# A change to a kernel

A Trainium2 kernel in raw Bass. Each change is traced through the code before it is run; then its result is given, and at the end why.

## The inputs

From the reference program:

~~~python
D_MODEL = 1024
BATCH = 1
SEQ = 128
DEPTH = 2
DEC_BATCH = 1
DEC_SEQ = 256
PAST_LEN = 128
GRID_W = 64
MIX_W = D_MODEL
NA_HEADS = 8
NA_HD = MIX_W // 2 // NA_HEADS
NA_W = NA_HEADS * NA_HD
NA_KH = 8
NA_KW = 16
NA_QCB = 16
NA_KCB = 32
CTX_QBLK = 128
GDN_HEADS = 4
GDN_DK = MIX_W // 2 // GDN_HEADS
GDN_DV = GDN_DK
GDN_W = GDN_HEADS * GDN_DV
CONV_K = 5
GDN_CHUNK = 64
ROPE_BASE = 10000.0
N_GROUPS = 4
EXP_PER_GROUP = 4
N_EXPERTS = N_GROUPS * EXP_PER_GROUP
TOP_K = 2
EXPERT_FF = D_MODEL // 2
EPS = 1e-6
N_IN = 3 * NA_W + 4 * GDN_W + 4 * GDN_HEADS
SPLITS = (NA_W, 2 * NA_W, 3 * NA_W, 3 * NA_W + 3 * GDN_W, 3 * NA_W + 4 * GDN_W, 3 * NA_W + 4 * GDN_W + 2 * GDN_HEADS)
kernel_name = "hybrid_na_gdn_hmoe_diffusion_step"
F32 = jnp.float32
~~~

The reference program's inputs, by name, type and shape:

~~~text
x_prompt: float32 [1, 128, 1024]
x_sample: float32 [1, 256, 1024]
c: float32 [1, 1024]
cache_k: float32 [1, 2, 128, 8, 64]
cache_v: float32 [1, 2, 128, 8, 64]
state_ssm: float32 [1, 2, 2, 4, 128, 128]
c_ctx: float32 [1024]
ada_w: float32 [2, 1024, 6144]
ada_b: float32 [2, 6144]
norm1_g: float32 [2, 1024]
norm2_g: float32 [2, 1024]
w_in: float32 [2, 1024, 3600]
w_out: float32 [2, 1024, 1024]
na_qn_g: float32 [2, 64]
na_kn_g: float32 [2, 64]
na_rpb: float32 [2, 8, 15, 31]
gdn_conv_w: float32 [2, 5, 1536]
gdn_a_log: float32 [2, 2, 4]
gdn_dt_bias: float32 [2, 2, 4]
gdn_norm_g: float32 [2, 128]
moe_w_rg: float32 [2, 1024, 4]
moe_b_rg: float32 [2, 4]
moe_w_re: float32 [2, 1024, 16]
moe_b_re: float32 [2, 16]
moe_w1: float32 [2, 16, 1024, 512]
moe_w3: float32 [2, 16, 1024, 512]
moe_w2: float32 [2, 16, 512, 1024]
~~~

## The kernel

This version passes the check below. Parts that the changes do not touch are left out, as marked.

~~~python
from contextlib import ExitStack
import concourse.bass as bass
import numpy as np
from concourse import mybir
ALU = mybir.AluOpType
ACT = mybir.ActivationFunctionType
F32 = mybir.dt.float32
BF16 = mybir.dt.bfloat16
I32 = mybir.dt.int32
U32 = mybir.dt.uint32
AX = mybir.AxisListType.X
P = 128
D = 1024
KC = D // P
CTX, LAT, PAST = 128, 256, 128
TOK = CTX + LAT
TILES = TOK // P
STREAM = [0, 1, 1]
DEPTH = 2
HEADS, HD = 8, 64
GRID_W, ROWS, NA_KW = 64, LAT // 64, 16
RPB_H, RPB_W = 15, 31
GH, GD = 4, 128
CONV = 5
N_IN = 3600
BA = 4 * GH
EXPERTS, GROUPS, PER = 16, 4, 4
EPS = 1e-6
BIG = 1.0e30
SLAB = 4096
N_ADA, N_WIN, N_OUT = 12, 7, 2
EARLY = 4
PRE_SLOTS = 5
# ... lines 34 to 40 stand in the diff
LAST = (BATCHES - 1) * P
STORED = [(BATCHES - b) // 2 for b in range(2)]
STEPS = [(0, 0, 4), (0, 4, 4)] + [(t, h, 2) for t in (1, 2) for h in range(0, HEADS, 2)]
N_STEPS = len(STEPS)
POINTS = 2 * N_STEPS + 2
RULE_AT = 4
SHARE = 4
BLOCK = 32
BLOCKS = P // BLOCK
MATS = TILES * GH
N_FIRST, N_SMALL = DEPTH + 2, 2 * DEPTH + 5
BIAS_ROWS = ROWS + 2
N_SCRAP = 1040
ARENA = 20992
def constants():
    t = np.arange(P)
    parts = {
        "ident": np.eye(P),
        "one": np.ones((P, 1)),
        "le": t[:, None] <= t[None, :],
        "ge": t[:, None] >= t[None, :],
        "gt": t[:, None] > t[None, :],
        "lt": t[:, None] < t[None, :],
    }
    half = GD // 2
    freq = (10000.0 ** (-np.arange(0, half, 2, dtype=np.float32) / np.float32(half))).astype(np.float32)
    tok = np.arange(LAT)
    cos, sin = np.zeros((P, 2, 2, 32), np.float32), np.zeros((P, 2, 2, 32), np.float32)
    for tile in range(2):
        for axis, pos in enumerate((tok // GRID_W, tok % GRID_W)):
            ang = pos[tile * P:(tile + 1) * P].astype(np.float32)[:, None] * freq
# ... lines 72 to 79 left out
    parts["first"] = np.broadcast_to(EXPERTS * 1.0 - np.arange(EXPERTS), (P, EXPERTS))
    parts["row0"] = np.broadcast_to(np.arange(EXPERTS) * 1.0, (P, EXPERTS))
    parts["slot"] = np.broadcast_to(t.astype(np.float64), (P, P))
# ... lines 83 to 98 left out
        out.append(first + [("win", l, j) for j in WIN_ORDER] + ada + [("wout", l, j) for j in range(N_OUT)])
    return out
def mixing_plan(slabs):
    products, rows_at, cols_at = [[[] for _ in range(POINTS)] for _ in range(3)]
    first, last = 2, POINTS - 3
    for i, s in enumerate(slabs):
        point = first + (2 * i + 1) * (last - first) // (2 * len(slabs))
        products[point].append(s)
        if i % SHARE == SHARE - 1:
            rows_at[point + 1].append(s)
            cols_at[point + 2].append(s)
    return list(zip(products, rows_at, cols_at))
def strips(s):
    return [divmod(QUAD * s + u, UNITS) for u in range(QUAD)]
def quad_experts(s):
    return sorted({r for r, _ in strips(s)})
def expert_plan():
    last = {r: max(s for s in range(UNITS) if r in quad_experts(s)) for r in range(QUAD)}
    phases = []
    for n in range(BATCHES + 1):
        if n < BATCHES:
            phases += [("a", n), ("b", n)]
        if n:
            phases.append(("y", n - 1))
    needed, given_back = [], []
    for what, n in phases:
        q, s = divmod(n, UNITS)
        for r in quad_experts(s):
            slab = (QUAD * q + r, "aby".index(what))
            if slab not in needed:
# ... lines 129 to 142 stand in the diff
        turn[slab] = held[place[slab]]
    return phases, loads, place, turn, held
class Counts:
    def __init__(self):
        self.seen = {}
    def __call__(self, sem, more=1):
        self.seen[sem.name] = self.seen.get(sem.name, 0) + more
        return self.seen[sem.name]
def over(ap, n):
    return ap.unsqueeze(2).broadcast_to([ap.shape[0], ap.shape[1], n])
def jobs_of(step):
    _, h0, n = STEPS[step]
    return [(2 * step + i, range(h0 + i, h0 + n, 2)) for i in range(2)]
N_SCORES = 2 * N_STEPS
def heads(ap, n):
    return ap.unsqueeze(1).broadcast_to([ap.shape[0], n, ap.shape[1]])
def chunk(step, d):
    return (0, 1 + d, 2 - d)[step]
def flat(a):
    return a.rearrange("p h n -> p (h n)")
def program(nc, x_prompt, x_sample, c, cache_k, cache_v, state_ssm, c_ctx, ada_w, ada_b, norm1_g,
            norm2_g, w_in, w_out, na_qn_g, na_kn_g, na_rpb, gdn_conv_w, gdn_a_log, gdn_dt_bias,
# ... lines 165 to 170 stand in the diff
            return ctx.enter_context(nc.sbuf_tensor(name, shape, dt))
        def sem(name):
            return ctx.enter_context(nc.semaphore(name))
        bank = [ctx.enter_context(nc.psum_tensor(f"bank{i}", [P, 512], F32)) for i in range(8)]
        tok_dram = nc.dram_tensor("tok_dram", [TOK, D], F32, kind="Internal").ap()
        raw_dram = nc.dram_tensor("raw_dram", [2, BLOCKS * MATS, BLOCK * BLOCK], F32, kind="Internal").ap()
        inv_dram = nc.dram_tensor("inv_dram", [2, 2, BLOCKS * MATS, BLOCK * BLOCK], F32, kind="Internal").ap()
        expert_dram = nc.dram_tensor("expert_dram", [(1 + OVER) * EXPERTS * CAP, D], F32, kind="Internal").ap()
        const = sb("const", list(tables.shape))
        ring = sb("ring", [P, PRE_SLOTS, SLAB])
        x = sb("x", [P, TILES, D])
        hT = sb("hT", [P, KC, TOK])
        cols = sb("cols", [P, 3, P])
        silu_c = sb("silu_c", [P, 16])
        silu_w = sb("silu_w", [P, KC, 32 + 2 * (SHARE - 1)])
        mods = sb("mod", [P, DEPTH, 48, 2])
        mrow = sb("mrow", [P, 2, 512])
        w_ba = sb("w_ba", [P, DEPTH, KC, BA])
        w_rt = sb("w_rt", [P, DEPTH, KC, GROUPS + EXPERTS])
        b_rt = sb("b_rt", [P, DEPTH, GROUPS + EXPERTS])
        head_g = sb("head_g", [P, DEPTH, 2, HD])
        gdn_g = sb("gdn_g", [P, DEPTH, GD])
        gate_c = sb("gate_c", [P, DEPTH, 2, 8])
        small = sb("small", [P, N_SCRAP])
        idx = sb("idx", [P, EXPERTS], U32)
        idx_now = sb("idx_now", [P, 2], U32)
        idx_row = sb("idx_row", [P, TILES, 2], U32)
        most = sb("most", [1, 1], I32)
        tokid_b = sb("tokid_b", [P, TILES, 2], BF16)
        arena = sb("arena", [P, ARENA])
# ... lines 201 to 209 left out
        at_now = [0]
        def take(n, reset=None):
            if reset is not None:
                at_now[0] = reset
            at_now[0] += n
            assert at_now[0] <= ARENA, at_now[0]
            return arena[:, at_now[0] - n:at_now[0]]
        ident, one_col = tab("ident"), tab("one")
        ones = one_col.broadcast_to([P, P])
        rows = take(3 * P, 0).rearrange("p (r n) -> p r n", r=3)
        gq = take(3 * 1536, 0).rearrange("p (t s h d) -> p t s h d", t=TILES, s=3, h=GH)
        zg = take(3 * 512).rearrange("p (t n) -> p t n", t=TILES)
        z = take(3 * 512, 6144).rearrange("p (t n) -> p t n", t=TILES)
        pT = z.rearrange("p t n -> p (t n)").rearrange("p (b n) -> p b n", b=2)
        v_sb = take(3 * 512).rearrange("p (t n) -> p t n", t=TILES)
        v_past = take(512)
        qT = take(4 * TOK).rearrange("p (h n) -> p h n", h=4)
        kT = take(4 * 512).rearrange("p (h n) -> p h n", h=4)
        turn = take(1536, 11288).rearrange("p (b h a n) -> p b h a n", b=3, h=8, a=2)
        diag1 = take(TILES * P, 11400).rearrange("p (t n) -> p t n", t=TILES)
        junk1 = take(1024, 13312)
        z_k = take(3 * 512, 13312).rearrange("p (t n) -> p t n", t=TILES)
        sq = take(1024, 15360).rearrange("p (b n) -> p b n", b=2)
        p_sb = take(768, 15360)
        turn_a = take(256, 16128).rearrange("p (h n) -> p h n", h=2)
        junk_c = take(768, 15360).rearrange("p (b t n) -> p b t n", b=2, t=TILES)
        CW = 2 + CTX + 2 + 2 + LAT + 2
        CO = CW - 4
        conv_in = take(2 * CW, 9728).rearrange("p (b n) -> p b n", b=2)
        conv_acc = take(2 * CO).rearrange("p (b n) -> p b n", b=2)
        decay_m = take(1024, 18432).rearrange("p (b h n) -> p b h n", b=2, h=GH)
        weighed = take(2 * MATS * P, 16384).rearrange("p (d m n) -> p d m n", d=2, m=MATS)
        k_past = take(512, 14848)
        bias = [take(4 * BIAS_ROWS * GRID_W, at).rearrange("p (h r n) -> p h r n", h=4, r=BIAS_ROWS) for at in (19456, 13312)]
        junk_g = k_past.rearrange("p (h n) -> p h n", h=GH)
        gate1 = [take(1024, 9728), take(1024, 12288)]
        work = ring[:, 0:3, :].rearrange("p s n -> p (s n)")
        inv = work[:, 0:3072].rearrange("p (d m n) -> p d m n", d=2, m=MATS)
        inv_t = [work[:, a:a + 768].rearrange("p (m n) -> p m n", m=MATS) for a in (3072, 7168)]
        gT = work[:, 4096:7168].rearrange("p (t h s n) -> p t h s n", t=TILES, h=GH, s=2)
        decays = work[:, 8192:11264].rearrange("p (d t h n) -> p d t h n", d=2, t=TILES, h=GH)
        sub_v, sub_x, sub_t = [work[:, 8192 + 1024 * i:9216 + 1024 * i] for i in range(3)]
        half_y = work[:, 11264:12032]
        turn_b = work[:, 12032:12288].rearrange("p (h n) -> p h n", h=2)
        def by_head(a):
            return a.rearrange("p (b h n) -> p b h n", b=2, h=GH)
        rest = by_head(work[:, 3072:4096])
        state_c = by_head(work[:, 7168:8192])
        k_end, state, v_new = by_head(sub_v), by_head(sub_x), by_head(sub_t)
        o_acc = [gq[:, t, 0] for t in range(TILES)]
        hT_flat = hT.rearrange("p k n -> p (k n)")
        late_T = hT_flat[:, 0:768].rearrange("p (t c n) -> p t c n", t=TILES, c=2)
        late_w = hT_flat[:, 768:1152].rearrange("p (t n) -> p t n", t=TILES)
# ... lines 263 to 269 stand in the diff
        diag2 = take(TILES * P, at_now[0] - 2048).rearrange("p (t n) -> p t n", t=TILES)
        junk2 = take(512)
        take(2048 - TILES * P - 512)
        sel = [a[:, 0:TILES * 2 * CAP].bitcast(BF16).rearrange("p (t n) -> p t n", t=TILES)
# ... lines 274 to 282 stand in the diff
            assert at_small[0] <= N_SCRAP
            return small[:, at_small[0] - n:at_small[0]]
        def smt(n):
            return sm(TILES * n).rearrange("p (t n) -> p t n", t=TILES)
        ss = sm(2 * TILES).rearrange("p (t n) -> p t n", t=TILES)
        v_now, y_now, t_now = sm(1), sm(1), sm(1)
        nv, ny, nt = sm(24), sm(24), sm(24)
        hss = sm(16).rearrange("p (b n) -> p b n", b=2)
        hr = sm(16).rearrange("p (b n) -> p b n", b=2)
        ba, beta, decay, ga, gabs, ea = smt(16), smt(8), smt(8), smt(8), smt(8), sm(8)
        qss, qr = smt(8), smt(8)
        neg_max, row_sum = smt(8), smt(8)
        gexp = sm(6 * MATS).rearrange("p (d w m) -> p d w m", d=2, w=3)
        n_exp = sm(2 * MATS).rearrange("p (d m) -> p d m", d=2)
        n_beta = smt(8)
        oss, orr = sm(12).rearrange("p (t n) -> p t n", t=TILES), sm(12).rearrange("p (t n) -> p t n", t=TILES)
        lg, r_exp = smt(20), smt(5)
        m_g, m_1, m_2, t3 = (sm(TILES) for _ in range(4))
        oh_g, v16, t16 = smt(4), smt(16), smt(16)
        w_tok, rowf, late, late_at = smt(2), smt(2), smt(2), smt(2)
        choice = sm(96).rearrange("p (t c n) -> p t c n", t=TILES, c=2)
        chosen, place, shifted = smt(16), smt(16), smt(16)
        pair_f, t1 = sm(8), sm(1)
        flags = sm(2 * BATCHES).rearrange("p (s n) -> p s n", s=2)
        flag_now = sm(2)
        consts_in, rows_in, weights_in, x_in = map(sem, ("consts_in", "rows_in", "weights_in", "x_in"))
        gates_in = sem("gates_in")
        dve_step, act_step, pool_step = map(sem, ("dve_step", "act_step", "pool_step"))
        for_dve, dve_emptied = sem("for_dve"), sem("dve_emptied")
# ... lines 312 to 318 stand in the diff
        zn_ready = sem("zn_ready")
        past_in, kv_stored = sem("past_in"), sem("kv_stored")
        bias_in, bias_ready = [sem(f"bias_in{i}") for i in range(2)], sem("bias_ready")
        s_ready = sem("s_ready")
        turn_ready, pv_done, o_na_ready = sem("turn_ready"), sem("pv_done"), sem("o_na_ready")
        pads_ready, conv_ready, silu_ready = sem("pads_ready"), sem("conv_ready"), sem("silu_ready")
        gates_x, gates_e, gates_ready = sem("gates_x"), sem("gates_e"), sem("gates_ready")
        sq_ready, qr_ready, gq_normed = sem("sq_ready"), sem("qr_ready"), sem("gq_normed")
        zg_scaled = sem("zg_scaled")
        decay_rhs, decay_kept, gsum_ready, gexp_ready = map(sem, ("decay_rhs", "decay_kept", "gsum_ready", "gexp_ready"))
        raw_ready, raw_out, raw_in = sem("raw_ready"), sem("raw_out"), sem("raw_in")
        solved, solved_out, solved_in, zeroed = map(sem, ("solved", "solved_out", "solved_in", "zeroed"))
        raw_out_b, raw_in_b, solved_t_in = sem("raw_out_b"), sem("raw_in_b"), sem("solved_t_in")
        pool_scaled = sem("pool_scaled")
        state_in, state_out = sem("state_in"), sem("state_out")
        osq_ready = sem("osq_ready")
        og_ready = sem("og_ready")
        tok_stored = sem("tok_stored")
        router_x, router_e = sem("router_x"), sem("router_e")
        routed, counted = sem("routed"), sem("counted")
        y_in = [sem(f"y_in{t}") for t in range(TILES)]
        late_ready, late_full, late_in, direct_full = map(sem, ("late_ready", "late_full", "late_in", "direct_full"))
        out_stored = sem("out_stored")
        def expert_sems(tag):
            names = ("step",
                     "sel", "list_full", "list_taken",
                     "transposed", "xT",
                     "a_full", "b_full", "silu", "h",
                     "hTp", "hT", "y_full", "y") + (("gathering",) if tag == "moe" else ("idx_copied", "go", "gate"))
            s = {k: sem(f"{tag}_{k}") for k in names}
            s["gathered"] = [sem(f"{tag}_gathered{b}") for b in range(2 if tag == "moe" else 1)]
            s["y_stored"] = [sem(f"{tag}_y_stored{b}") for b in range(2 if tag == "moe" else 1)]
            return s
# ... lines 352 to 359 stand in the diff
        pre_slot, pre_turn, held = {}, {}, [0] * PRE_SLOTS
        def place_of(slabs, i):
            first_win = [name[0] for name in slabs].index("win")
            if i < first_win:
                return i
            i -= first_win
            return WIN_SLOTS[i] if i < N_WIN else LATE_SLOTS[(i - N_WIN) % 2]
        def held_before(slabs, i):
            earlier = [name for name in slabs[:i] if pre_slot[name] == pre_slot[slabs[i]]]
            return earlier[-1] if earlier else None
        for slabs in PRE:
            for i, name in enumerate(slabs):
                pre_slot[name] = place_of(slabs, i)
                held[pre_slot[name]] += 1
# ... lines 374 to 380 stand in the diff
            users = [p for p in PHASES if p[0] == "aby"[held_last[1]] and p[1] // UNITS == held_last[0] // QUAD
                     and held_last[0] % QUAD in quad_experts(p[1] % UNITS)]
            assert PHASES.index(phase) >= PHASES.index(users[-1])
        slab_job = {}
        job = {}
        direct_banks = {}
        block = ctx.enter_context(nc.Block())
        @block.tensor
        def _(pe):
            n = Counts()
            jobs = {"dve": 0, "act": 0, "ada": 0}
            def dve_bank(*name):
                b = jobs["dve"]
                jobs["dve"] += 1
                job[name] = b + 1
                if b >= 3:
                    pe.wait_ge(dve_emptied, b - 2)
                return bank[b % 3]
            def act_bank(*name):
                b = jobs["act"]
                jobs["act"] += 1
                job[name] = b + 1
                if b >= 3:
                    pe.wait_ge(act_emptied, b - 2)
                return bank[4 + b % 3]
            def mm(out, lhsT, rhs, start=True, stop=True):
                return nc.tensor.matmul(out, lhsT, rhs, start=start, stop=stop)
            def tr(out, src, rows_=P):
                return nc.tensor.transpose(out, src, ident[0:rows_, 0:rows_])
            def tr4(b, src):
                for q in range(4):
# ... lines 412 to 444 left out
            for l in range(DEPTH):
                plan = mixing_plan([name for name in PRE[l][EARLY if l == 0 else 0:] if name[0] == "ada"])
                def point(p):
                    products, _, cols_ = plan[p]
# ... lines 449 to 661 left out
                def halves_first():
                    pe.wait_ge(dve_emptied, job["xt5", l])
                    for part in range(2):
                        b = dve_bank("y6", l, part)
                        for i in range(6):
                            m, c = 6 * part + i, slice(64 * i, 64 * i + 64)
# ... lines 668 to 670 left out
                def halves_last():
                    for part in range(2):
                        pe.wait_ge(dve_emptied, job["y6", l, part])
                        b = dve_bank("x6", l, part)
                        for i in range(6):
                            m, c = 6 * part + i, slice(64 * i, 64 * i + 64)
# ... lines 677 to 723 left out
                def rule(k):
                    if k == 0:
                        pairs_first()
                    elif k == 1:
                        pairs_last()
                    elif k == 2:
                        halves_first()
                    elif k == 3:
                        halves_last()
                    elif k == 4:
                        new_values(0)
                    elif k == 5:
# ... lines 736 to 742 left out
                    elif k == 6:
                        new_values(1)
                        queries_state(1)
                    elif k == 7:
                        keys_values(1)
                        weighed_values(1)
                    elif k == 8:
                        keys_state(2)
                    elif k == 9:
# ... lines 752 to 754 left out
                    elif k == 10:
                        weighed_values(2)
                    elif k == 13:
# ... lines 758 to 814 left out
                b = dve_bank("place", l)
# ... lines 816 to 843 left out
                def up(b, j, s_, w):
                    for k in range(KC):
                        for u, (r, _) in enumerate(strips(s_)):
# ... lines 847 to 849 left out
                def down(half, j, s_, w):
                    for k in range(4):
                        for u, (r, _) in enumerate(strips(s_)):
                            at = slice(STRIP * u, STRIP * (u + 1))
                            w2 = slot(w[r]).rearrange("p (k n) -> p k n", k=4)
# ... lines 855 to 857 left out
                def batch_slabs(l, c_, m):
                    q, s_ = divmod(c_, UNITS)
                    w = {}
                    for r in quad_experts(s_):
                        slab = (QUAD * q + r, m)
                        pe.wait_ge(moe_in[PLACE[slab]], 16 * (l * HELD[PLACE[slab]] + TURN[slab]))
                        w[r] = MOE_SLOTS[PLACE[slab]]
# ... lines 865 to 913 left out
                def run_spare(s, slab_sems, again):
                    with pe.Fori(0, EXPERTS // QUAD) as q:
                        for s_ in range(UNITS):
                            n = q * UNITS + (again * BATCHES + s_)
                            r0 = quad_experts(s_)[0]
                            w = [{r: MOE_SLOTS[2 * m + r - r0] for r in quad_experts(s_)} for m in range(3)]
# ... lines 920 to 933 left out
                lists(es, l * EXPERTS)
# ... lines 935 to 938 left out
                with pe.If(top > CAP):
                    pe.wait_ge(es["list_taken"], (l + 1) * EXPERTS // QUAD)
                    for again in range(OVER):
                        lists(spare[l], again * EXPERTS)
                        run_spare(spare[l], spare_in[l], again)
                    lists(spare[l], OVER * EXPERTS)
# ... lines 945 to 950 left out
        def _(sp):
# ... lines 952 to 978 left out
            def put(position, m, e, done):
                src = EXPERT_W[m][:, bass.ds(e, 1)]
                dst = slot(MOE_SLOTS[position]).rearrange("p (o k n) -> p o k n", o=1, k=src.shape[2])
# ... lines 982 to 989 left out
            for l in range(DEPTH):
# ... lines 991 to 1015 left out
                            sp.dma_start(inv[at, d, :, at], src).then_inc(solved_in, 16)
                    for d in range(2):
                        sp.dma_start(state[:, d], state_ssm[0, l, d].rearrange("h k v -> k h v")).then_inc(state_in, 16)
                def load_slab(name):
                    kind, layer, j = name
                    weights = {"ada": ada_w, "win": w_in, "wout": w_out}[kind]
                    src = weights[layer].rearrange("(k p) n -> p k n", p=P)[:, :, j * 512:(j + 1) * 512]
                    sp.dma_start(wide(pre_slot[name]), src).then_inc(slab_in[pre_slot[name]], 16)
                for i, name in enumerate(PRE[l]):
                    if l and i < len(AHEAD):
                        continue
                    if l and i == len(AHEAD):
                        sp.wait_ge(y_in[TILES - 1], 32 * l)
                        sp.wait_ge(es["y"], 2 * BATCHES * l)
                    if held_before(PRE[l], i):
                        slab_done(held_before(PRE[l], i))
                    elif l:
                        sp.wait_ge(es["y_full"], 2 * BATCHES * l)
                    load_slab(name)
                    if name == ("win", 0, 3):
                        gate_weights()
                    if name == ("win", l, 5):
                        bias_rows(0)
                        if l == 0:
                            small_weights()
                    if name == ("win", l, 2):
                        blocks_out()
                    if i == len(PRE[l]) - N_OUT + 1 - len([a for a in PRE[l][EARLY if l == 0 else 0:] if a[0] == "ada"]):
                        blocks_back()
                        sp.wait_ge(act_emptied, job["qkT", l, 1, 2])
                        sp.wait_ge(kv_stored, 32 * (l + 1))
# ... lines 1047 to 1055 stand in the diff
                        sp.wait_ge(state_out, 32 * (l + 1))
                    else:
                        slab_done([name for name in PRE[l] if pre_slot[name] == s][-1])
                    load(slab)
                sp.wait_ge(counted, l + 1)
                top = sp.value_load(most[0:1, 0:1])
                with sp.If(top > CAP):
                    s = spare[l]
                    sp.wait_ge(es["gathered"][0], 16 * (l * BATCHES // 2 + 1))
                    for p in range(6):
                        sp.wait_ge(moe_in[p], 16 * (l * HELD[p] + 1))
                    sp.sem_inc(s["go"])
                    for again in range(OVER):
                        with sp.Fori(0, EXPERTS // QUAD) as q:
                            for s_ in range(UNITS):
                                n_ = q * UNITS + (again * BATCHES + s_)
                                for m in range(3):
                                    for o, r in enumerate(quad_experts(s_)):
                                        put(2 * m + o, m, q * QUAD + (l * EXPERTS + r), spare_in[l][2 * m + o])
                                store_y(s, n_, 0, q * UNITS + ((again + 1) * BATCHES + s_))
                                sp.wait_ge(s["y_stored"][0], n_ * 16 + 16)
                                sp.sem_inc(s["go"])
                    sp.dma_start(expert_dram[LAST:LAST + P, :], y_e[:, 0, :]).then_inc(s["y_stored"][0], 16)
                    for slab, _ in LOADS[0:6]:
                        put(PLACE[slab], slab[1], l * EXPERTS + slab[0], spare_in[l][PLACE[slab]])
                    sp.wait_ge(s["y_stored"][0], 16 * (OVER * BATCHES + 1))
# ... lines 1082 to 1088 stand in the diff
                        sp.wait_ge(es[{"a": "a_full", "b": "b_full", "y": "y_full"}[what]], 2 * n_ + 2 if what == "y" else n_ + 1)
                    for slab in freed:
                        load(slab)
                    if what == "y" and n_ < (l + 1) * BATCHES - 1:
                        store_y(es, n_, n_ % 2, n_ - l * BATCHES)
                    for j in ahead:
                        load_slab(("win", l + 1, j))
            for t in range(TILES):
                sp.wait_ge(x_ready, TILES * (2 * DEPTH - 1) + t + 1)
                dst = y_prompt[0] if t == 0 else y_sample[0, (t - 1) * P:t * P]
                sp.dma_start(dst, x[:, t, :]).then_inc(out_stored, 16)
            sp.wait_ge(out_stored, 16 * TILES)
            sp.wait_ge(kv_stored, 32 * DEPTH)
            sp.wait_ge(state_out, 32 * DEPTH)
            for b in range(2):
                sp.wait_ge(es["y_stored"][b], 16 * DEPTH * STORED[b])
        @block.scalar
        def _(act):
            n = Counts()
            def filled(*name):
                act.wait_ge(for_act, job[name])
                return bank[4 + (job[name] - 1) % 3]
            def link(ins):
                ins.then_inc(act_step, 1)
                act.wait_ge(act_step, n(act_step))
            def f(out, in_, func=ACT.Copy, **kw):
                return nc.scalar.activation(out, in_, func, **kw)
            act.wait_ge(consts_in, 16)
            one = one_col
            act.wait_ge(dve_emptied, job["cols",])
            f(silu_c[:], cols[:, 2, 0:16], ACT.Exp, scale=-1.0).then_inc(c_exp, 1)
# ... lines 1120 to 1128 left out
            def modulated(l, which, t):
                shift, scale = ((0, 1), (3, 4))[which - 1]
                b = filled("norm", l, which, t, 1)
                for q in range(4):
                    k, s = 4 + q, STREAM[t]
# ... lines 1134 to 1136 left out
            def gate_rows(l, which, streams=(0, 1)):
                for s in streams:
                    dst = gate1[s] if which == 1 else gate2[:, s, :]
# ... lines 1140 to 1142 left out
            for l in range(DEPTH):
                def norm_squares(t):
                    if l:
                        act.wait_ge(x_ready, 6 * l - 2 + t)
                    elif t == 0:
# ... lines 1148 to 1250 left out
                def probs_T(step):
# ... lines 1252 to 1254 left out
                    for i, (no, _) in enumerate(jobs_of(step)):
# ... lines 1256 to 1264 left out
                def rule(k):
# ... lines 1266 to 1271 left out
                    elif k == 6:
# ... lines 1273 to 1278 left out
                    elif k == 9:
                        mixed_T("og", 0, 4)
                    elif k == 11:
# ... lines 1282 to 1287 left out
                    elif k == 13:
# ... lines 1289 to 1301 left out
                def out_squares(t, half):
                    if half:
                        act.wait_ge(x_ready, 6 * l + t + 1)
                    else:
                        act.wait_ge(x_half, 3 * l + t + 1)
# ... lines 1307 to 1334 left out
                def silu(s, n_, j, once=False):
# ... lines 1336 to 1338 left out
                    f(silu_a[:, j, :], bank[2][:], ACT.Silu).then_inc(s["silu"], 1)
# ... lines 1340 to 1345 left out
                with act.If(top > CAP):
                    for again in range(OVER):
                        with act.Fori(0, EXPERTS // QUAD) as q:
# ... lines 1349 to 1365 left out
        def _(dve):
# ... lines 1367 to 1377 left out
            def tt(out, a, b, op=ALU.mult):
                return vec.tensor_tensor(out, a, b, op)
# ... lines 1380 to 1431 left out
            def other_rows(l, t):
                dve.wait_ge(y_in[t], 32 * (l + 1))
                link(stt(x[:, t, :], y_first[:, t, :], w_tok[:, t, 0:1], x[:, t, :], ALU.mult, ALU.add))
                stt(x[:, t, :], y_second[:, t, :], w_tok[:, t, 1:2], x[:, t, :], ALU.mult, ALU.add).then_inc(x_ready, 1)
# ... lines 1436 to 1439 left out
            def ada_col(slab):
                _, layer, last = slab
# ... lines 1442 to 1447 left out
                if last in (3, 11):
                    dve.wait_ge(dve_emptied, job[("mod_col", *slab)])
                    m, g0 = (1, 96) if last == 3 else (4, 112)
                    part = mods[:, layer, m * KC:(m + 1) * KC, :]
                    link(stt(part, part, 1.0, over(cols[:, 0, g0 + KC * layer:g0 + KC * layer + KC], 2),
# ... lines 1453 to 1455 left out
            for l in range(DEPTH):
                mod = mods[:, l]
                plan = mixing_plan([name for name in PRE[l][EARLY if l == 0 else 0:] if name[0] == "ada"])
                def point(p):
                    _, rows_, cols_ = plan[p]
# ... lines 1461 to 1464 left out
                def modulated(which, t):
                    shift, scale = ((0, 1), (3, 4))[which - 1]
                    s = STREAM[t]
# ... lines 1468 to 1523 left out
                def lengths_and_turn(t):
                    qk = gq[:, t, 0:2].rearrange("p s h d -> p (s h) d")
                    ins = tt(qk, qk, over(qr[:, t, :], GD))
                    if t:
# ... lines 1528 to 1531 left out
                        tt(turn[:, 0], x1, cos_)
                        tt(turn[:, 1], x2, sin_)
                        link(tt(turn[:, 2], x1, sin_))
                        link(tt(x1, turn[:, 0], turn[:, 1], ALU.subtract))
                        link(tt(turn[:, 0], x2, cos_))
                        ins = tt(x2, turn[:, 2], turn[:, 0], ALU.add)
                    ins.then_inc(gq_normed, 1)
                for c in range(12):
# ... lines 1540 to 1543 left out
                    for tap in range(CONV):
# ... lines 1545 to 1547 left out
                        elif tap < CONV - 1:
# ... lines 1549 to 1594 left out
                def substitution():
# ... lines 1596 to 1601 left out
                    for j in range(BLOCK - 2, 0, -1):
                        m = BLOCK - 1 - j
                        below = v3[:, 0:j, j + 1:BLOCK]
                        part = sub_x[0:n_rows, 0:j * m].rearrange("p (j m) -> p j m", j=j)
                        link(tt(part, v3[:, 0:j, j:j + 1].broadcast_to([n_rows, j, m]),
                                v3[:, j:j + 1, j + 1:BLOCK].broadcast_to([n_rows, j, m])))
                        link(tt(below, below, part, ALU.add))
# ... lines 1609 to 1667 left out
                def rule(k):
# ... lines 1669 to 1671 left out
                    elif k == 1:
# ... lines 1673 to 1681 left out
                    elif k == 2:
                        for part in range(2):
                            b = filled("y6", l, part)
                            vec.tensor_copy(half_y[:, 384 * part:384 * part + 384], b[:, 0:384]).then_inc(dve_emptied, 1)
                    elif k == 3:
                        for part in range(2):
                            b = filled("x6", l, part)[:, 0:384].rearrange("p (m n) -> p m n", m=6)
                            m = slice(6 * part, 6 * part + 6)
                            vec.tensor_copy(inv[low, 0, m, high], b[low])
                            vec.tensor_copy(inv[high, 1, m, low], b[high]).then_inc(dve_emptied, 1)
                    elif k == 4:
                        new_values(0)
                    elif k == 5:
# ... lines 1695 to 1698 left out
                    elif k == 6:
                        new_values(1)
                    elif k == 7:
# ... lines 1702 to 1718 left out
                    elif k == 8:
                        keys_state(2)
                    elif k == 9:
# ... lines 1722 to 1728 left out
                                last = stt(o_acc[t][:, h, :], b[:, h * P:(h + 1) * P], gexp[:, d, 0, m:m + 1], o_acc[t][:, h, :],
                                           ALU.mult, ALU.add)
                            last.then_inc(dve_emptied, 1)
                    elif k == 10:
                        for d in range(2):
                            acc = flat(o_acc[chunk(2, d)])
                            b = filled("av", l, 2, d)
                            dve.wait_ge(dve_emptied, job["qs", l, 2, d])
                            tt(acc, acc, b[:], ALU.add).then_inc(dve_emptied, 1)
                    elif k == 12:
                        dve.wait_ge(osq_ready, 3 * l + 3)
                        inverse_root(flat(orr[:, 1:3, :]), flat(oss[:, 1:3, :]), 1.0 / GD)
                        gated(1)
                        gated(2)
                maxima(0)
                turns(0)
                for step in range(N_STEPS):
                    if step + 1 < N_STEPS:
                        maxima(step + 1)
                    rule(2 * step - RULE_AT)
                    point(2 * step)
                    if step + 1 < N_STEPS:
                        turns(step + 1)
                    rule(2 * step + 1 - RULE_AT)
                    point(2 * step + 1)
                point(POINTS - 2)
                point(POINTS - 1)
                dve.wait_ge(act_emptied, job["gate", l, 1, 1, 1])
                def out_half(t, j):
                    b = filled("wout", l, j, t)
# ... lines 1759 to 1767 stand in the diff
                    lg4, oh, top, t3_ = lg[:, t, 0:4], oh_g[:, t, :], m_g[:, t:t + 1], t3[:, t:t + 1]
                    tt(lg[:, t, :], b[:, 0:20], b_rt[:, l, :], ALU.add).then_inc(dve_emptied, 1)
                    dve.wait_ge(dve_emptied, job["logits", l, t])
                    link(vec.reduce_max(top, lg4, AX))
                    link(stt(oh, lg4, top, first_4, ALU.is_equal, ALU.mult))
                    link(vec.reduce_max(t3_, oh, AX))
                    link(ts(oh, oh, t3_, -BIG, ALU.not_equal, ALU.mult))
                def best_experts(t):
                    v, one_hot, t3_ = v16[:, t, :], t16[:, t, :], t3[:, t:t + 1]
                    link(tt(v.rearrange("p (g j) -> p g j", g=4), lg[:, t, 4:20].rearrange("p (g j) -> p g j", g=4),
                            over(oh_g[:, t, :], 4), ALU.add))
                    for c_, top in enumerate((m_1[:, t:t + 1], m_2[:, t:t + 1])):
                        link(vec.reduce_max(top, v, AX))
                        link(stt(one_hot, v, top, first_16, ALU.is_equal, ALU.mult))
                        link(vec.reduce_max(t3_, one_hot, AX))
                        link(ts(choice[:, t, c_, :], one_hot, t3_, op0=ALU.is_equal))
                        if c_ == 0:
                            link(stt(v, choice[:, t, 0, :], -BIG, v, ALU.mult, ALU.add))
                    tt(chosen[:, t, :], choice[:, t, 0, :], choice[:, t, 1, :], ALU.add).then_inc(routed, 1)
                out_half(0, 0)
                out_half(0, 1)
                token_scale(l, 2, 0)
                out_half(1, 0)
                modulated(2, 0)
                out_half(1, 1)
                token_scale(l, 2, 1)
                best_group(0)
                best_experts(0)
                out_half(2, 0)
                modulated(2, 1)
# ... lines 1798 to 1806 left out
                b = filled("place", l)
                stt(place, b[:, 0:48].rearrange("p (t n) -> p t n", t=TILES), 1.0, chosen, ALU.add,
                    ALU.mult).then_inc(dve_emptied, 1)
                dve.wait_ge(dve_emptied, job["place", l])
# ... lines 1811 to 1815 left out
                def lists(s, first, offset, behind_first=None):
# ... lines 1817 to 1819 left out
                    link(ts(shifted, place, -float(offset + 1), op0=ALU.add))
# ... lines 1821 to 1829 left out
                    for group in range(4):
                        for t in range(TILES):
                            ins = tt(sel[group % 2][:, t, :].rearrange("p (e n) -> p e n", e=4), heads(tab("slot")[:, 0:CAP], 4),
# ... lines 1833 to 1839 left out
                lists(es, l * EXPERTS, 0, count)
# ... lines 1841 to 1847 left out
                link(stt(t16, heads(tab("row0"), TILES), float(CAP), place, ALU.mult, ALU.add))
                for again in range(1, OVER + 1):
                    link(ts(shifted, place, float(again * CAP + 1), float((EXPERTS - 1) * CAP), ALU.is_ge, ALU.mult))
# ... lines 1851 to 1855 left out
                for t in range(TILES):
                    for c_ in range(2):
                        ins = ts(late_T[:, t, c_, :], tab("slot"), late_at[:, t, c_:c_ + 1], w_tok[:, t, c_:c_ + 1],
# ... lines 1859 to 1865 left out
                def product(s, n_, j, once=False):
# ... lines 1867 to 1870 left out
                    tt(h_e[:, j, :], silu_a[:, j, :], bank[3][:]).then_inc(s["h"], 1)
                def latent_gate(flag):
                    return ts(row_gate, gate2[:, 1, :], flag, op0=ALU.mult)
                def context_gate(flag):
                    return stt(row_gate, gate2[:, 0, :], flag, row_gate, ALU.mult, ALU.add)
# ... lines 1876 to 1887 left out
                def result(s, n_, j, once=False):
                    for half in range(2):
# ... lines 1890 to 1893 left out
                        tt(y_e[:, j, c0:c0 + 512], bank[6 + half][:], row_gate[:, c0:c0 + 512]).then_inc(s["y"], 1)
                top = dve.value_load(most[0:1, 0:1])
                with dve.If(top > CAP):
                    for again in range(OVER):
                        dve.wait_ge(spare[l]["go"], again * BATCHES + 1)
                        lists(spare[l], again * EXPERTS, (again + 1) * CAP)
                        with dve.Fori(0, EXPERTS // QUAD) as q:
# ... lines 1901 to 1907 left out
                    lists(spare[l], OVER * EXPERTS, 0)
# ... lines 1909 to 1920 left out
        def _(pool):
# ... lines 1922 to 1926 left out
            def tt(out, a, b, op=ALU.mult):
                return gp.tensor_tensor(out, a, b, op)
            pool.wait_ge(consts_in, 16)
            for l in range(DEPTH):
                if l:
                    pool.wait_ge(x_ready, 6 * l)
# ... lines 1933 to 1981 left out
                for t in range(TILES):
                    pool.wait_ge(act_emptied, job["tok", l, t, 1])
                    pool.dma_start(tok_dram[t * P:(t + 1) * P, :], tok_sb[:, t, :]).then_inc(tok_stored, 16)
                pool.wait_ge(tok_stored, 48 * (l + 1))
                first, end = l * BATCHES, (l + 1) * BATCHES
                for n_ in range(first, end):
                    c_ = n_ - first
                    if c_ % UNITS == 0:
                        pool.wait_ge(es["list_taken"], l * EXPERTS // QUAD + c_ // UNITS + 1)
# ... lines 1991 to 1996 left out
                    if c_ == 0:
                        pool.wait_ge(counted, l + 1)
                        top = pool.value_load(most[0:1, 0:1])
                        with pool.If(top > CAP):
                            s = spare[l]
                            for again in range(OVER):
                                pool.wait_ge(s["list_taken"], (again + 1) * EXPERTS // QUAD)
                                with pool.Fori(0, EXPERTS // QUAD) as q:
# ... lines 2005 to 2013 left out
                            pool.wait_ge(s["list_taken"], (OVER + 1) * EXPERTS // QUAD)
# ... lines 2015 to 2019 left out
                def gather_rows(rows_):
                    for t in range(TILES):
                        for c_, dst in enumerate((y_first, y_second)):
# ... lines 2023 to 2026 left out
                with pool.If(top > CAP):
                    for b in range(2):
                        pool.wait_ge(es["y_stored"][b], 16 * (l + 1) * STORED[b])
                    gather_rows((1 + OVER) * EXPERTS * CAP)
# ... lines 2031 to 2056 left out
~~~

## The check

Each version is built for the chip and then run in the instruction-level simulator with its race detector on. The run must end, and the outputs must be finite and agree with the reference within bounds. A version can fail by a data race, a semaphore race, a deadlock, NaN or inf, wrong values, a read of memory that it has not written, or a refusal by the build. The simulator fills memory that was never written with NaN and refuses most reads of bytes that still belong to an earlier tile.

## Change 1, to the kernel above

~~~diff
--- before.py
+++ after.py
@@ -34,7 +34,7 @@
 WIN_ORDER = [6, 3, 4, 5, 0, 1, 2]
 WIN_SLOTS = [4, 1, 0, 3, 4, 3, 4]
 LATE_SLOTS = [3, 4]
-MOE_SLOTS = [0, 1, 2, 5, 3, 4]
+MOE_SLOTS = [0, 1, 2, 5, 3, 4, 6]
 STRIP, UNITS, QUAD = 32, 3, 4
 CAPACITY = STRIP * UNITS
 BATCHES = EXPERTS * UNITS // QUAD
@@ -129,14 +129,14 @@
                 needed.append(slab)
             if last[r] == s:
                 given_back.append((slab, (what, n)))
-    place, turn, held = {}, {}, [0] * 6
+    place, turn, held = {}, {}, [0] * len(MOE_SLOTS)
     loads = []
     for i, slab in enumerate(needed):
-        if i < 6:
+        if i < len(MOE_SLOTS):
             place[slab] = i
             loads.append((slab, None))
         else:
-            old, phase = given_back[i - 6]
+            old, phase = given_back[i - len(MOE_SLOTS)]
             place[slab] = place[old]
             loads.append((slab, phase))
         held[place[slab]] += 1
@@ -165,6 +165,9 @@
             gdn_norm_g, moe_w_rg, moe_b_rg, moe_w_re, moe_b_re, moe_w1, moe_w3, moe_w2, tables,
             y_prompt, y_sample, new_k, new_v, new_state, where, CAP=CAPACITY):
     OVER = (TOK + CAP - 1) // CAP - 1
+    PHASES, LOADS, PLACE, TURN, HELD = expert_plan()
+    kept = [MOE_SLOTS[PLACE[EXPERTS - e, 2]] for e in (2, 1)]
+    ROW_SLOTS = [i for i in (5, 6, 2) if i not in kept][:2]
     ctx = ExitStack()
     with ctx:
         def sb(name, shape, dt=F32):
@@ -263,7 +266,9 @@
         slot5 = take(SLAB, 0)
         x_e = take(2048).rearrange("p (b n) -> p b n", b=2)
         xT_e = take(2048).rearrange("p (b k n) -> p b k n", b=2, k=KC)
-        silu_a = take(1024).rearrange("p (b n) -> p b n", b=2)
+        silu_a = hT_flat[:, 1920:2944].rearrange("p (b n) -> p b n", b=2)
+        row_gate = take(1024)
+        out_part = row_gate.rearrange("p (b n) -> p b n", b=2)
         h_e = take(1024).rearrange("p (b n) -> p b n", b=2)
         hT_e = take(1024).rearrange("p (b k n) -> p b k n", b=2, k=4)
         y_e = take(2048).rearrange("p (b n) -> p b n", b=2)
@@ -274,9 +279,10 @@
                for a in (take(768), hT_flat[:, 1152:1920])]
         gate2 = take(2048).rearrange("p (s n) -> p s n", s=2)
         tok_sb = take(3072).rearrange("p (t n) -> p t n", t=TILES)
-        row_gate = take(1024)
-        y_first = slot5[:, 0:3072].rearrange("p (t n) -> p t n", t=TILES)
-        y_second = ring[:, 2, 0:3072].rearrange("p (t n) -> p t n", t=TILES)
+        slot6 = take(SLAB, at_now[0] - 3072)
+        def slot(s):
+            return ring[:, s, :] if s < PRE_SLOTS else (slot5, slot6)[s - PRE_SLOTS]
+        y_first, y_second = [slot(i)[:, 0:3072].rearrange("p (t n) -> p t n", t=TILES) for i in ROW_SLOTS]
         at_small = [0]
         def sm(n):
             at_small[0] += n
@@ -312,7 +318,7 @@
         for_act, act_emptied = sem("for_act"), sem("act_emptied")
         ada_full, ada_taken = sem("ada_full"), sem("ada_taken")
         slab_in = [sem(f"slab_in{i}") for i in range(PRE_SLOTS)]
-        moe_in = [sem(f"moe_in{i}") for i in range(6)]
+        moe_in = [sem(f"moe_in{i}") for i in range(len(MOE_SLOTS))]
         c_exp, silu_c_ready = sem("c_exp"), sem("silu_c_ready")
         ss_ready, scale_ready = sem("ss_ready"), sem("scale_ready")
         x_half, x_ready = sem("x_half"), sem("x_ready")
@@ -352,8 +358,6 @@
         es = expert_sems("moe")
         spare = [expert_sems(f"over{l}") for l in range(DEPTH)]
         spare_in = [[sem(f"over{l}_in{i}") for i in range(6)] for l in range(DEPTH)]
-        def slot(s):
-            return ring[:, s, :] if s < PRE_SLOTS else slot5
         def wide(s):
             return slot(s).rearrange("p (k n) -> p k n", k=KC)
         PRE = pre_slabs()
@@ -374,7 +378,6 @@
                 pre_turn[name] = held[pre_slot[name]]
         def arrived(eng, *name):
             eng.wait_ge(slab_in[pre_slot[name]], 16 * pre_turn[name])
-        PHASES, LOADS, PLACE, TURN, HELD = expert_plan()
         AHEAD = [(("y", BATCHES - 2), 6), (("y", BATCHES - 1), 3)]
         for phase, j in AHEAD:
             held_last = [slab for slab, _ in LOADS if MOE_SLOTS[PLACE[slab]] == WIN_SLOTS[WIN_ORDER.index(j)]][-1]
@@ -1047,9 +1050,11 @@
                         bias_rows(1)
                 def load(slab):
                     put(PLACE[slab], slab[1], l * EXPERTS + slab[0], moe_in[PLACE[slab]])
-                for slab, _ in LOADS[0:6]:
+                for slab, _ in LOADS[0:len(MOE_SLOTS)]:
                     s = MOE_SLOTS[PLACE[slab]]
-                    if s == 5:
+                    if s == 6:
+                        sp.wait_ge(tok_stored, 48 * (l + 1))
+                    elif s == 5:
                         sp.wait_ge(for_act, job["og", l, 2])
                     elif s < 3:
                         sp.wait_ge(dve_emptied, job["av", l, 2, 1])
@@ -1082,7 +1087,7 @@
                     sp.sem_inc(s["go"])
                 for phase in PHASES:
                     what, n_ = phase
-                    freed = [slab for slab, phase in LOADS[6:] if phase == (what, n_)]
+                    freed = [slab for slab, phase in LOADS[len(MOE_SLOTS):] if phase == (what, n_)]
                     n_ += l * BATCHES
                     ahead = [j for at, j in AHEAD if at == phase and l + 1 < DEPTH]
                     if freed or ahead:
@@ -1759,9 +1764,9 @@
                     if t:
                         dve.wait_ge(*((x_ready, 6 * l + t) if j else (x_half, 3 * l + t)))
                     part = x[:, t, j * 512:(j + 1) * 512]
-                    tt(silu_a[:, j, :], b[:], gate1[STREAM[t]][:, j * 512:(j + 1) * 512]).then_inc(dve_emptied, 1)
+                    tt(out_part[:, j, :], b[:], gate1[STREAM[t]][:, j * 512:(j + 1) * 512]).then_inc(dve_emptied, 1)
                     dve.wait_ge(dve_emptied, job["wout", l, j, t])
-                    tt(part, part, silu_a[:, j, :], ALU.add).then_inc(x_ready if j else x_half, 1)
+                    tt(part, part, out_part[:, j, :], ALU.add).then_inc(x_ready if j else x_half, 1)
                 first_4, first_16 = tab("first")[:, EXPERTS - 4:EXPERTS], tab("first")
                 def best_group(t):
                     b = filled("logits", l, t)
~~~

### Trace

1. The diff, hunk by hunk.
 - `MOE_SLOTS` gains a seventh place, slot 6. `expert_plan` uses `len(MOE_SLOTS)` for `held`, the initial loads and the reuse index.
 - `PHASES, LOADS, PLACE, TURN, HELD` move to the top of `program`. `kept` and `ROW_SLOTS` are new.
 - `silu_a` moves to `hT_flat[:, 1920:2944]`. `row_gate` takes the arena place that `silu_a` had, and `out_part` is a second view of it.
 - `slot6 = take(SLAB, at_now[0] - 3072)`. `slot()` moves up. `y_first` and `y_second` come from `ROW_SLOTS`.
 - `moe_in` gets seven semaphores. The old `slot` and the old plan call go.
 - SP loads seven slabs at first, slot 6 behind `tok_stored`. Later loads come from `LOADS[7:]`.
 - `out_half` uses `out_part` in place of `silu_a`.

2. Arena sums, in fp32 columns.
 slot5 is 0..4096, `x_e` 4096..6144, `xT_e` 6144..8192, `row_gate`/`out_part` 8192..9216, `h_e` 9216..10240, `hT_e` 10240..11264, `y_e` 11264..13312.
 `diag2` starts at 13312-2048 = 11264 and is 384 wide; `junk2` and the filler of 1152 bring the cursor back to 13312.
 `sel[0]` is 13312..14080, `gate2` 14080..16128, `tok_sb` 16128..19200.
 `slot6` is 16128..20224, below 20992. It covers `tok_sb` and the old `row_gate` columns only. `hT_flat` has 8*384 = 3072 columns, so 2944 fits.

3. Slot plan by hand. `quad_experts` gives [0,1], [1,2], [2,3]; `BATCHES` is 12.
 Needed order (A, B, Y for m = 0, 1, 2): A0 A1 B0 B1 A2 B2 Y0 | Y1 A3 B3 Y2 A4 A5 B4 B5 Y3 ...
 Given back: A0(a0) B0(b0) A1(a1) B1(b1) Y0(y0) A2,A3(a2) B2,B3(b2) Y1(y1) ...
 First trips: Y1 takes place 0 at a0, A3 place 2 at b0, B3 place 1 at a1, Y2 place 3 at b1, A4 place 6 at y0.
 Middle: B6 takes place 6 at a3; A8 takes place 2 at y3, and its first use is a6; Y7 takes place 4 at b5.
 Last: Y12 place 4 at b9, Y13 place 6 at y8, A15 place 0 at y8, B15 place 3 at a10, Y14 place 2 at b10, Y15 place 4 at y9.
 Could a slab be freed only in the phase that needs it? Among the tight ones is Y13: freed after y8, used in y9, with a10 and b10 between. Y14 is freed at b10 and first used at y10. No cycle.

4. `ROW_SLOTS`: `kept` is the slots of (14,2) and (15,2), that is places 2 and 4, slots 2 and 3. Filtering (5, 6, 2) leaves 5 and 6. So `y_first` is slot 5 and `y_second` is slot 6.
 Can a gather overwrite a slab that the PE still reads? SP stores only while `n_ < (l + 1) * BATCHES - 1`, so the final batch y11 may still run during the gather. It reads Y14 and Y15 in slots 2 and 3. Slot 5 last holds B15, read in b11, before y10. Slot 6 last holds Y13, read in y9 and y10, whose stored result follows those matmuls. The exact wait before `gather_rows` is left out; the overflow form prints `es["y_stored"][b], 16 * (l + 1) * STORED[b]`. STORED is 6 and 5, eleven batches, so y10 is included. The choice stays clear of both late slabs.

5. Counts. Place 6 holds Y0, A4, B6, B9, Y10, Y13, so `HELD[6]` is 6. The PE waits `16 * (l * HELD + TURN)`: 16 for Y0 at l=0 and 112 at l=1. The reload for A4 follows phase y0, after the PE has consumed Y0, so each increment is separated from the previous wait.

6. AHEAD assertions. (y10, 6) goes to slot 4, place 5, whose last slab is A14; its users are a10 and a11, both before y10. (y11, 3) goes to slot 1, place 1, last B14, users b10 and b11, before y11. Both asserts hold.

7. Loading slot 6 for layer l. `sp.wait_ge(tok_stored, 48 * (l + 1))` waits for all three stores of `tok_sb`, 3*16 per layer, and Pool waits on the same total. The Trainium skill's DMA page says only the full count means landed, and no fourth store is in flight, so the full count is meaningful. SP sits at its seventh load while it waits. Does the token path need SP then? All of `PRE[l]`, wout included, was issued before these loads, and the batch gathers follow `tok_stored` on Pool. No cycle.
 The older tenants of 16128..20224 are `weighed` (16384..19456), `decay_m`, `turn_a` and `bias[0]` (19456..20992). They belong to mixing; DVE's `out_half` runs after its last mixing point and feeds the norm that `tok_sb` comes from. Ordered.

8. Spare path. It uses `2 * m + o`, places 0..5, and restores `LOADS[0:6]`. Does it damage Y0 in place 6? Place 6 is slot 6; `put` in the spare loop never reaches it, so not restoring it is right. Its gather and lists use `x_e` and `sel`, outside 16128..20224. SP waits only for places 0..5 because only those are overwritten.

9. `silu_a` in `hT`. Neighbours: `late_T` 0..768, `late_w` 768..1152, `sel[1]` 1152..1920, `silu_a` 1920..2944; disjoint. ACT writes it from `bank[2]` once the PE has filled it, after the PE's earlier reads of `hT` for the token transposes and router. The tensor page gives matmuls starting and completing in program order.
 Next layer: ACT's `modulated` writes k = 4..7, columns 1536..3072, over `silu_a`. ACT first waits `x_ready` at `6 * l - 2 + t`, which DVE raises in `other_rows` after its last `product`. DVE's reads are thus finished.

10. `row_gate` and `out_part`. `out_part` lies exactly where `silu_a` lay, so its relation to `v_sb` (7680..9216) is unchanged. `gate1` is 9728..10752 and 12288..13312, no overlap. `row_gate` is written and read by DVE in the printed lines; its first write comes after the router's `link` chain, each waiting on a later DVE instruction than `out_half`. At l+1, writers of `v_sb` come after `x_ready`, hence after the last `result`. The product still goes through `dve.wait_ge(dve_emptied, job["wout", l, j, t])` before the add reads `out_part`.

11. `y_second` in the arena across layers. It is now 16128..19200, read in `other_rows`. One next-layer tenant that touches it is `sq[:, 1]`, 15872..16384, overlapping tile 0's rows only. Squares of any tile need its `hT`, which needs its `x_ready`, after tile 0's rows were read. `junk1` is 13312..14336 and clear. `bias[0]` is loaded by SP after `("win", l, 5)`, behind the `y_in` and `es["y"]` waits, so it cannot overtake reads of slot 6 at 19456..20224.
 Some next-layer writers are in left-out lines; those printed show no earlier use.

12. Names. `slot` is defined after `slot5` and `slot6` and before its first use. `PLACE[EXPERTS - e, 2]` is the key (14, 2), present. One more semaphore is added; a full total cannot be formed from the print, but growth is one.

13. Weighing. No certain fault appears. The riskiest new access is the gather into slot 6 as `y_second`; it is closed by `ROW_SLOTS` avoiding `kept` and by Y13 ending in y10. Second is the slot 6 load over `tok_sb`, closed by the `tok_stored` wait. The forecast is a pass, with doubt left only in unprinted lines.

Verdict before the run: it passes the check (chance of passing: 86 in 100).

### Result

The version passed the check. It also gave the right result on a Trainium2 chip.

## Why change 1 passed

A near version failed with a data race:

~~~text
RaceCondition: Single-core race (core 0)
WRITE(hT) without proper synchronization with prior op READ(hT) which is PE instruction #939, but this WRITE is only synchronized with PE instructions through #933.
Prior Instruction I-1274 :  PE Matmult out=[dt.float32@bank2_set:[[512, 128], [1, 512]]] in=[dt.float32@ring_set+18944:[[20480, 128], [1, 512]], dt.float32@hT_set+1920:[[3072, 128], [1, 128]]] start_tensor_calc=False stop_tensor_calc=False tile_size=(128, 128) tile_position=(0, 0) 
[cut]
~~~

From that version to this one:

~~~diff
--- before.py
+++ after.py
@@ -269,4 +269,5 @@
         silu_a = hT_flat[:, 1920:2944].rearrange("p (b n) -> p b n", b=2)
         row_gate = take(1024)
+        out_part = row_gate.rearrange("p (b n) -> p b n", b=2)
         h_e = take(1024).rearrange("p (b n) -> p b n", b=2)
         hT_e = take(1024).rearrange("p (b k n) -> p b k n", b=2, k=4)
@@ -1764,7 +1765,7 @@
                         dve.wait_ge(*((x_ready, 6 * l + t) if j else (x_half, 3 * l + t)))
                     part = x[:, t, j * 512:(j + 1) * 512]
-                    tt(silu_a[:, j, :], b[:], gate1[STREAM[t]][:, j * 512:(j + 1) * 512]).then_inc(dve_emptied, 1)
+                    tt(out_part[:, j, :], b[:], gate1[STREAM[t]][:, j * 512:(j + 1) * 512]).then_inc(dve_emptied, 1)
                     dve.wait_ge(dve_emptied, job["wout", l, j, t])
-                    tt(part, part, silu_a[:, j, :], ALU.add).then_inc(x_ready if j else x_half, 1)
+                    tt(part, part, out_part[:, j, :], ALU.add).then_inc(x_ready if j else x_half, 1)
                 first_4, first_16 = tab("first")[:, EXPERTS - 4:EXPERTS], tab("first")
                 def best_group(t):
~~~

The weakest place is `silu_a = hT_flat[:, 1920:2944]`. `hT` has 384 columns per k, so this view covers its k = 5 and 6 chunks and the first 256 columns of k = 7. During `out_half`, those chunks are still the left operand of the output products that the PE runs ahead on. In `out_half(0, 0)` the only wait before the first write is `filled("wout", l, j, t)`, which covers the PE no further than that product, while `dve_bank` lets the PE go on into other banks.

This version writes `out_part`, in arena columns 8192 to 9216, so DVE's temporary never touches `hT`. ACT's `silu_a` writes come in the expert phase, after the router and token path.

The near version kept `tt(silu_a[:, j, :], b[:], ...)` there. Its message names a write to `hT` ordered only through PE #933, against the read by #939. That read starts at `hT` column 1920 = 5*384. Its weights start at `ring` column 18944 = 4*4096 + 5*512, so it is the k = 5 step of a product using slot 4. If #933 closed one eight-step product, #939 is the sixth step of the next. The writer is likely the first `tt` of `out_half`; the message does not name it.

The deciding rule comes from the code and the message: a wait for one product does not cover later reads by the PE. In the starting kernel `silu_a` lay in the arena at the same columns.

The trace in hindsight. No step's conclusion is found false, but step 7's list of the older tenants of 16128..20224 is incomplete: it omits `sq[:, 1]` (15872..16384), which step 11 names. The plan, the places, the counts of `HELD[6]` = 6 and 112, and the arena columns all recount correctly.

Steps 9 and 10 bear most on the result. Step 9 orders ACT's writes to `silu_a`; step 10 finds `out_part` clear of `gate1`. Neither asks why `out_half` had to leave `silu_a`: the PE still reads `hT` for later output products, so the main risk was only half closed.

Steps 4, 7, 10 and 11 lean on left-out lines: the ordinary wait before `gather_rows`, the first writes of `row_gate`, and the next layer's early arena writers. The pass on the simulator and the right result on the chip settle these for the paths that ran. Whether the overflow path of step 8 ran is not shown.

To carry over. When a scratch view moves into a buffer the PE reads, check every user of that name, and for each write find a wait that covers the last PE read of those columns, since a wait for one finished product does not cover products the PE has already gone on to.
